# A change to a kernel

A Trainium2 kernel in raw Bass. Each change is traced through the code before it is run; then its result is given, and at the end why.

## The inputs

From the reference program:

~~~python
D_MODEL = 1024
BATCH = 1
SEQ = 1024
DEPTH = 1
BLOCK = 128
HEAD_DIM = 64
A_HEADS = 4
A_QK = 32
A_V = 2 * A_QK
B_QHEADS = 4
B_KVHEADS = 2
B_WINDOW = 128
C_PATTERNS = ((128, 1), (512, 4), (2048, 16))
C_HEADS = 4
D_HEADS = 4
D_TOPK_MAX = 256
IDX_HEADS = 8
IDX_DIM = 32
REL_BUCKETS = 32
REL_MAX_DIST = 2048
A_BIAS0 = 0
B_BIAS0 = A_BIAS0 + A_HEADS
C_BIAS0 = B_BIAS0 + B_QHEADS
D_BIAS0 = C_BIAS0 + len(C_PATTERNS) * C_HEADS
N_BIAS_HEADS = D_BIAS0 + D_HEADS
N_BRANCH = 4
BRANCH_WIDTH = 256
N_EXPERTS = 16
N_GROUPS = 4
EXPERTS_PER_GROUP = N_EXPERTS // N_GROUPS
TOP_K = 2
GROUP_SCORE_TOPK = 2
D_FF_EXPERT = 256
MOE_BLOCK = 128
DEEPNORM_ALPHA = (2 * DEPTH) ** 0.25
DEEPNORM_BETA = (8 * DEPTH) ** -0.25
IN_WIDTH = sum(w for _, w in IN_SPLITS)
kernel_name = 'hybrid_gated_four_mixer_deepnorm_moe'
_drawn_inputs = setup_inputs
def setup_inputs(seed: int = 0) -> dict:
    key = jax.random.key(seed)
    ks = jax.random.split(key, 21)
    L, D, E, F = DEPTH, D_MODEL, N_EXPERTS, D_FF_EXPERT
    def nrm(k, shape, s):
        return jax.random.normal(k, shape, jnp.float32) * s
    return {
        'x': nrm(ks[0], (BATCH, SEQ, D), 1.0),
        'c': nrm(ks[1], (BATCH, D), 1.0),
        'rel_table': nrm(ks[2], (REL_BUCKETS, N_BIAS_HEADS), 0.5),
        'w_router': nrm(ks[3], (D, E), D ** -0.5),
        'b_router': nrm(ks[4], (E,), 0.01),
        'w_ada': nrm(ks[5], (L, D, 6 * D), 0.1 * D ** -0.5),
        'b_ada': nrm(ks[6], (L, 6 * D), 0.01),
        'w_in': nrm(ks[7], (L, D, IN_WIDTH), D ** -0.5),
        'a_lambda_q': nrm(ks[8], (L, 2, A_QK), 0.1),
        'a_lambda_k': nrm(ks[9], (L, 2, A_QK), 0.1),
        'a_subln_g': 1.0 + nrm(ks[10], (L, A_V), 0.01),
        'b_sinks': nrm(ks[11], (L, B_QHEADS), 0.5),
        'w_branch': nrm(ks[12], (L, N_BRANCH, BRANCH_WIDTH, D), BRANCH_WIDTH ** -0.5),
        'w_out': nrm(ks[13], (L, D, D), DEEPNORM_BETA * D ** -0.5),
        'ln1_g': 1.0 + nrm(ks[14], (L, D), 0.01),
        'ln1_b': nrm(ks[15], (L, D), 0.01),
        'w_exp_gate': nrm(ks[16], (L, E, D, F), D ** -0.5),
        'w_exp_up': nrm(ks[17], (L, E, D, F), D ** -0.5),
        'w_exp_down': nrm(ks[18], (L, E, F, D), DEEPNORM_BETA * F ** -0.5),
        'ln2_g': 1.0 + nrm(ks[19], (L, D), 0.01),
        'ln2_b': nrm(ks[20], (L, D), 0.01),
    }
def setup_inputs(seed=0):
    import zlib
    import numpy as np
    out = dict(_drawn_inputs(seed))
    spreads = {}
    factors = {'a_subln_g': 7.229, 'b_sinks': 23.08, 'ln2_g': 32.247, 'ln2_b': 33.487}
    for name, (base, spread) in spreads.items():
        noise = np.random.default_rng([zlib.crc32(name.encode()), seed]).standard_normal(out[name].shape)
        drawn = base * np.exp(spread * noise) if base else spread * noise
        out[name] = __import__('jax').numpy.asarray(drawn.astype(out[name].dtype))
    for name, factor in factors.items():
        out[name] = (out[name] * factor).astype(out[name].dtype)
    return out
~~~

## The kernel

This version passes the check below. Parts that the changes do not touch are left out, as marked.

~~~python
import math
from contextlib import ExitStack
import numpy as np
import concourse.bass as bass
from concourse import mybir
F32 = mybir.dt.float32
ALU = mybir.AluOpType
ACT = mybir.ActivationFunctionType
AX = mybir.AxisListType
P = 128
D = 1024
S = 1024
KT = D // P
NT = S // P
HALF = 512
# ... lines 16 to 22 left out
TOPK = 256
# ... lines 24 to 29 left out
COL = {}
# ... lines 31 to 33 left out
TABLES = (("A", 0, 1024, 1023, 1, 1023), ("B", 4, 256, 255, 1, 127), ("C0", 8, 256, 255, 1, 128),
# ... lines 35 to 39 left out
TAB_W = _o
def table_constants():
    onehot = np.zeros((32, TAB_W), np.float32)
# ... lines 43 to 55 left out
    blockones = np.zeros((P, P), np.float32)
    blockones[:64, :64] = blockones[64:, 64:] = 1.0 / 64
    tri = np.where(np.arange(P)[None, :] <= np.arange(P)[:, None], 0.0, MASKED).astype(np.float32)
    iota = np.broadcast_to(np.arange(16, dtype=np.float32) - 99.0, (P, 16)).copy()
    p = np.arange(P, dtype=np.float32)
    return dict(before=(p[:, None] < p[None, :]).astype(np.float32), ones=np.ones((P, P), np.float32),
                iota_row=np.broadcast_to(p, (P, P)).copy(),
                token_id=(p[:, None] + P * np.arange(NT, dtype=np.float32)[None, :]), onehot=onehot, tabmask=mask, headsel=sel.reshape(4, 256), blockones=blockones,
                ident=np.eye(P, dtype=np.float32), causal=tri, iota=iota)
N_TAB = sum(-(-(x[2] + P) // HALF) for x in TABLES)
def build(nc, t, out, scratch):
    ctx = ExitStack()
    with ctx:
        def sb(name, shape, dt=F32):
            return ctx.enter_context(nc.sbuf_tensor(name, shape, dt))
        def sem(name):
            return ctx.enter_context(nc.semaphore(name))
        KB = 256
        uT_ = sb("uT", [P, KT, S])
        oT_ = sb("oT", [P, 4, 2, S])
        ring_ = sb("ring", [P, 2, KT * HALF])
        qkv_ = sb("qkv", [P, 32 * KB])
        strips_ = sb("strips", [P, 30 * KB])
        SR = sb("SR", [P, 4, S])
        PT = sb("PT", [P, 2, S])
        isel = sb("isel", [P, 4224])
        ident = sb("ident_sb", [P, P])
        causal = sb("causal_sb", [P, P])
        bones = sb("bones_sb", [P, P])
        hsel = sb("hsel_sb", [4, 2, P])
        iota = sb("iota_sb", [P, 16])
        badaT = sb("badaT", [P, 48])
        modT = sb("modT", [P, 48])
        cT = sb("cT", [P, 2, KT])
# ... lines 90 to 95 stand in the diff
        iw = sb("iw", [P, NT, 8])
        mx = sb("mx", [P, 224 + 8])
        negm = sb("negm", [P, 224 + 8])
        den = sb("den", [P, 224 + 8])
        rec = sb("rec", [P, 224 + 8])
        top8 = sb("top8", [P, 8])
        stats = sb("stats", [P, 2, 2, 6])
        mv = sb("mv", [P, 2, 2])
        sd = sb("sd", [P, 2])
        slot_idx = sb("slot_idx", [P, NB], mybir.dt.int32)
        slot_now = sb("slot_now", [P, 2], mybir.dt.int32)
        block_expert = sb("block_expert", [P, NB], mybir.dt.int32)
        block_new = sb("block_new", [P, NB], mybir.dt.int32)
        block_slot = sb("block_slot", [P, NB], mybir.dt.int32)
        dest_idx = sb("dest_idx", [P, 2 * NT], mybir.dt.int32)
        uT, oT = uT_, oT_
        ring = [ring_[:, i, :].rearrange("p (k n) -> p k n", k=KT) for i in range(2)]
# ... lines 113 to 117 left out
        xn = qkv_[:, 0:8 * S].rearrange("p (t n) -> p t n", t=NT)
        mrg = xn
        yacc = xn
        x1 = oT_[:, :, :, :].rearrange("p a b s -> p (a b) s")
        vT = uT_
        stripAD = strips_[:, 0:4 * S].rearrange("p (h s) -> p h s", h=4)
        stripB = strips_[:, 4 * S:5 * S].rearrange("p (h s) -> p h s", h=4)
        stripC = [strips_[:, 5 * S:6 * S].rearrange("p (h s) -> p h s", h=4),
# ... lines 126 to 130 left out
        psT = ctx.enter_context(nc.psum_tensor("psT", [P, S], F32))
        XG, XT, YB = (qkv_[:, 2 * i * S:2 * (i + 1) * S].rearrange("p (r s) -> p r s", r=2) for i in range(3))
        SIG, HN, HT = (qkv_[:, 6 * S + i * HALF:6 * S + (i + 1) * HALF].rearrange("p (r s) -> p r s", r=2) for i in range(3))
        before, ones, iota_row = (SR[:, 3, i * P:(i + 1) * P] for i in range(3))
        token_id = SR[:, 3, 3 * P:3 * P + NT]
        onehots = SR[:, 0:2, :].rearrange("p r s -> p (r s)")
        block_hot = SR[:, 2, 0:2 * NT * NB].rearrange("p (c b) -> p c b", b=NB)
        route = strips_[:, 6 * S:6 * S + 11 * P].rearrange("p (r t e) -> p r t e", r=11, t=NT)
        small = strips_[:, 6 * S + 11 * P:6 * S + 12 * P]
# ... lines 140 to 146 stand in the diff
        lam_sum = sem("lam_sum")
        lam_exp = sem("lam_exp")
        mod_sum = sem("mod_sum")
        mod_ready = sem("mod_ready")
# ... lines 151 to 157 stand in the diff
        relu_taken = sem("relu_taken")
        relu_used = sem("relu_used")
        biased = sem("biased")
        probs_ready = sem("probs_ready")
        diff_ready = sem("diff_ready")
        pT_ready, pT_copied = sem("pT_ready"), sem("pT_copied")
# ... lines 164 to 197 left out
        dve_step, act_step = sem("dve_step"), sem("act_step")
# ... lines 199 to 204 left out
        PROJ = {}
        WITH_ADA = ("C0", "C1", "C2", "A")
# ... lines 207 to 221 left out
        BASE = {"B": 0, "C0": 32, "C1": 64, "C2": 96, "A": 128, "D": 192}
# ... lines 223 to 252 left out
        def tile_tokens(ap, name, j):
            if name == "C1":
                return ap.rearrange("p (a r) -> p r a", r=4)[:, j // 2, (j % 2) * P:(j % 2) * P + P]
            if name == "C2":
                return ap.rearrange("p (a r) -> p r a", r=8)[:, j, :]
            return ap[:, j * P:(j + 1) * P]
        def half_in_order(dst, src, name, hf):
            if name in ("C1", "C2"):
                r = 4 if name == "C1" else 8
# ... lines 262 to 265 left out
        def rows_to_tokens(dst, src, name, hf):
            if name in ("C1", "C2"):
                r = 4 if name == "C1" else 8
# ... lines 269 to 271 left out
        RAW = {"A": 0, "B": 1, "C0": 2, "C1": 0, "C2": 3, "D": 3}
        def stand(eng, n):
            eng.drain().then_inc(phase, 1)
            eng.wait_ge(phase, 5 * n)
        picks = qkv_[:, 0:4 * S].rearrange("p (r s) -> p r s", r=4)
        ytmp = SR[:, 0:2, :]
        yout = qkv_[:, 4 * S:6 * S].rearrange("p (r s) -> p r s", r=2)
        picked = strips_[:, 6 * S + 7 * P:6 * S + 8 * P]
        earlier = PT[:, 1, 0:(NT + 1) * NE]
        topw, rank, blk, moved = (PT[:, 1, 2 * P + 2 * NT * i:2 * P + 2 * NT * (i + 1)] for i in range(4))
        blk_sum = PT[:, 1, 3 * P:3 * P + NB]
# ... lines 283 to 296 stand in the diff
        def blocks(eng, step_of):
            step_of(0, 0, 0)
            step_of(1, 1, 1)
            step_of(2, 0, 2)
            step_of(3, 1, 3)
            with eng.Fori(2, NB // 2) as i:
# ... lines 303 to 310 stand in the diff
            src = scratch["shifted"][h, 0:P * (TAB_W + P)].rearrange("(p n) -> p n", p=P)[:, c0:c0 + width]
            eng.dma_start(dst, src).then_inc(s, 16)
# ... lines 313 to 350 stand in the diff
            sp.wait_ge(gcols_out, 32)
            for r, src in enumerate((scratch["gates"][0:1, :], t["ln1_g"], t["ln1_b"],
                                     scratch["gates"][1:2, :], t["ln2_g"], t["ln2_b"])):
                sp.dma_start(rows[:, r, :], src.broadcast_to([P, D])).then_inc(rows_in, 16)
            for d in range(KT):
                if d >= 2:
                    sp.wait_ge(wb_used, d - 1)
                for b in range(4):
                    c0 = COL["gate"] + b * D + d * P
                    sp.dma_start(ring[d % 2][:, :, b * P:(b + 1) * P],
                                 w[:, c0:c0 + P].rearrange("(k p) n -> p k n", p=P)).then_inc(wb_in[d % 2], 16)
                    sp.dma_start(PT[:, d % 2, b * 256:(b + 1) * 256].rearrange("p (k n) -> p k n", k=2),
                                 t["w_branch"][0, b, :, d * P:(d + 1) * P].rearrange("(k p) n -> p k n", p=P)
                                 ).then_inc(wb_in[d % 2], 16)
            stand(sp, 2)
            for dst, name in ((before, "before"), (ones, "ones"), (iota_row, "iota_row"), (token_id, "token_id")):
                sp.dma_start(dst, t[name]).then_inc(moe_const_in, 16)
            for hf in range(2):
                sp.dma_start(ring[hf], t["w_out"][0][:, hf * HALF:(hf + 1) * HALF]
                             .rearrange("(k p) n -> p k n", p=P)).then_inc(wo_in, 16)
            for j in range(NT):
                if j >= 2:
                    sp.wait_ge(x1_ready, j - 1)
                    sp.dma_start(scratch["x1"][(j - 2) * P:(j - 1) * P, :], x1[:, j - 2, :]).then_inc(x1_out, 16)
                sp.dma_start(SR[:, j % 2, :], t["x"][0, j * P:(j + 1) * P, :]).then_inc(xr_in[j % 2], 16)
            for j in (NT - 2, NT - 1):
                sp.wait_ge(x1_ready, j + 1)
                sp.dma_start(scratch["x1"][j * P:(j + 1) * P, :], x1[:, j, :]).then_inc(x1_out, 16)
            stand(sp, 3)
            sp.dma_start(PT[:, 0, 0:P].rearrange("p (k e) -> p k e", k=KT),
# ... lines 381 to 383 left out
            sp.wait_ge(slots_ready, 1)
            def load_weights(b, r, least):
# ... lines 386 to 389 left out
                if refill(b):
                    sp.wait_ge(gu_ready, b - 1)
# ... lines 392 to 395 left out
                if refill(b):
                    sp.wait_ge(down_ready, b - 1)
                sp.dma_start(down_all[:, bass.ds(slot, 1), :].rearrange("p a (k n) -> p (a k) n", k=2),
                             t["w_exp_down"][0, bass.ds(e, 1), :, :].rearrange("e (k p) n -> p (e k) n", p=P),
                             cond=new).then_inc(e_in[r], 16)
            blocks(sp, load_weights)
            for j in range(NT):
                sp.wait_ge(fin_ready, j + 1)
                sp.dma_start(out[0, j * P:(j + 1) * P, :], yout[:, j % 2, :]).then_inc(out_done[j % 2], 16)
            for o in out_done:
                sp.wait_ge(o, 16 * NT // 2)
        @block.tensor
        def _(pe):
            mm = nc.tensor.matmul
            n_out = 0
# ... lines 411 to 414 left out
            n_ada = 0
            last_pt = {0: 0, 1: 0}
            def landed(n):
                pe.wait_ge(w_landed[n % 2], 16 * sum(len(chunks[i]) for i in range(n % 2, n + 1, 2)))
            def bank():
                if n_out >= 2:
                    pe.wait_ge(out_taken, n_out - 1)
                return pb[n_out % 2]
            def norm_bank():
# ... lines 424 to 435 stand in the diff
                for c in range(0, width + P, HALF):
                    wd = min(HALF, width + P - c)
                    if n >= 2:
                        pe.wait_ge(tab_taken, n - 1)
                    at = TAB_OFF[name] + c
                    mm(psS[n % 2][0:4, 0:wd], PT[0:32, 0, h0:h0 + 4], onehot[:, at:at + wd],
                       start=True, stop=True).then_inc(tab_ready, 1)
# ... lines 443 to 453 stand in the diff
                    o = bank()
                    for q in range(4):
                        last = nc.tensor.transpose(o[:, q * P:(q + 1) * P], xn[:, 4 * hf + q, k * P:(k + 1) * P], ident[:])
                    last.then_inc(out_ready, 1)
                    n_out += 1
            pe.wait_ge(out_taken, n_out)
            def project_T(n, cols, with_ada=False):
                nonlocal n_out, n_ada
                for c in range(cols):
                    for hf in range(2):
                        o = bank()
                        for k in range(KT):
                            last = mm(o[:], ring[n % 2][:, k, c * P:(c + 1) * P], uT[:, k, hf * HALF:(hf + 1) * HALF],
# ... lines 467 to 482 stand in the diff
                    o = bank()
                    for k in range(KT):
                        last = mm(o[:, 0:cols], tile_tokens(uT[:, k, :], name, j), ring[n % 2][:, k, at:at + cols],
                                  start=(k == 0), stop=(k == KT - 1))
                    last.then_inc(out_ready, 1)
                    n_out += 1
            landed(4)
            project_T(4, 3)
            project_V(4, "I", 8, 384)
            pe.drain().then_inc(w_used, 1)
            pe.wait_ge(out_taken, n_out)
            for j in range(2, NT):
                for h in range(8):
# ... lines 496 to 498 left out
                    for c in range(0, (j + 1) * P, HALF):
                        wd = min(HALF, (j + 1) * P - c)
                        last = mm(psS[s % 2][:, c:c + wd], qT[r:r + 32, h // 4, j * P:(j + 1) * P],
# ... lines 502 to 505 left out
            for name in ORDER:
                n = PROJ[name]
                landed(n)
                project_T(n, 2 + KCOLS[name], name in WITH_ADA)
                pe.drain().then_inc(w_used, 1)
                landed(n + 1)
                project_V(n + 1, name, VCOLS[name])
                pe.drain().then_inc(w_used, 1)
                pe.wait_ge(out_taken, n_out)
# ... lines 515 to 549 left out
                def weigh_values(i):
# ... lines 551 to 553 left out
                    pe.wait_ge(pT_copied, BANKS[BASE[name] + (2 * i if name == "A" else i)])
# ... lines 555 to 559 left out
                    last.then_inc(out_ready, 1)
# ... lines 561 to 569 left out
                pe.wait_ge(out_taken, n_out)
                if name in ("B", "D"):
                    pe.wait_ge(cols_ready, 1 if name == "B" else 3)
                    for pr in range(2):
                        for hf in range(2):
                            o = norm_bank()
                            for q in range(4):
                                c0 = (4 * (4 * hf + q) + 2 * pr) * 64
# ... lines 578 to 580 left out
                if name == "C2":
                    for g in range(3):
                        for stat in (mx, den):
                            for hf in range(2):
                                o = norm_bank()
                                for q in range(4):
                                    c0 = BASE[f"C{g}"] + 4 * (4 * hf + q)
# ... lines 588 to 597 left out
                if name == "A":
                    for i in range(4):
                        pe.wait_ge(sq_ready, i + 1)
                        mm(norm_bank(), bones[:], bm[:, i % 2, 0:HALF], start=True, stop=True).then_inc(norm_ready, 1)
# ... lines 602 to 606 left out
            for d in range(KT):
# ... lines 608 to 624 left out
                pe.drain().then_inc(wb_used, 1)
            stand(pe, 2)
            pe.wait_ge(wo_in, 32)
            def to_vT(j):
                nonlocal n_out
                pe.wait_ge(x1_ready, j + 1)
                for hf in range(2):
# ... lines 632 to 635 left out
                    last.then_inc(out_ready, 1)
# ... lines 637 to 649 left out
            pe.wait_ge(out_taken, n_out)
# ... lines 651 to 661 left out
            mm(pb[0][:, P:P + NE], ones, earlier[:, P:P + NE], start=True, stop=True).then_inc(ranks, 1)
# ... lines 663 to 691 left out
            def down(b, r, slot):
# ... lines 693 to 695 left out
                for c in range(2):
                    for f in range(2):
                        last = mm(psS[r][:, c * HALF:(c + 1) * HALF], HT[:, r, f * P:(f + 1) * P],
# ... lines 699 to 713 left out
        def _(act):
            fn = nc.scalar.activation
            n_out = n_self = n_pt = n_vT = 0
            def take(dst, src, scale=1.0, bias=None):
                nonlocal n_out
                act.wait_ge(out_ready, n_out + 1)
                if bias is None:
                    ins = fn(dst, src, ACT.Copy, scale=scale)
                else:
                    ins = fn(dst, src, ACT.Identity, scale=scale, bias=bias)
                ins.then_inc(out_taken, 1)
# ... lines 725 to 750 stand in the diff
                    take(dst[:, hf * HALF:(hf + 1) * HALF], nxt()[:])
            for j in range(NT):
                take(iw[:, j, :], nxt()[:, 0:8])
            s = 0
            for j in range(2, NT):
                for h in range(8):
                    act.wait_ge(scores_ready, s + 1)
                    if s >= 4:
                        act.wait_ge(relu_used, s - 3)
                    fn(SR[:, s % 4, 0:(j + 1) * P], psS[s % 2][:, 0:(j + 1) * P], ACT.Relu).then_inc(relu_taken, 1)
                    s += 1
            for name in ORDER:
                scale = (32 if name == "A" else 64) ** -0.5
                for c in range(2 + KCOLS[name]):
# ... lines 765 to 773 stand in the diff
                def exps(i):
                    h, j, k0, k1 = todo[i]
                    n = (k1 - k0) * P
                    for m in range(2 if name == "A" else 1):
                        a = BASE[name] + (2 * i + m if name == "A" else i)
                        act.wait_ge(biased, a + 1)
                        fn(SR[:, a % 4, 0:n], SR[:, a % 4, 0:n], ACT.Exp, bias=negm[:, a:a + 1],
                           accum_out=den[:, a:a + 1]).then_inc(probs_ready, 1)
                def copy_probs(i):
                    nonlocal n_pt
                    h, j, k0, k1 = todo[i]
                    u = ORDER.index(name) * 32 + i
                    if u >= 2 and i < 2:
                        pass
                    elif i >= 2:
                        act.wait_ge(out_ready, n_out)
                    for b, c in enumerate(range(k0, k1, 4)):
                        wd = (min(c + 4, k1) - c) * P
                        act.wait_ge(pT_ready, n_pt + 1)
                        fn(PT[:, u % 2, b * HALF:b * HALF + wd], psT[:, b * HALF:b * HALF + wd], ACT.Copy).then_inc(pT_copied, 1)
                        n_pt += 1
                def take_output(i):
                    h, j, k0, k1 = todo[i]
                    dst = tile_tokens(oT[:, RAW[name], h // 2, :], name, j)
                    take(dst[(h % 2) * 64:(h % 2) * 64 + 64], nxt()[0:64, 0:P])
# ... lines 799 to 809 left out
                if name == "C2":
                    for g in range(3):
                        act.wait_ge(shift_ready, g + 1)
                        fn(fac[g], fac[g], ACT.Exp).then_inc(shift_exp, 1)
                if name == "A":
                    for i in range(4):
                        act.wait_ge(ms_ready, i + 1)
                        fn(bm[:, i % 2, 0:HALF], bm[:, i % 2, 0:HALF], ACT.Sqrt, bias=epsc[:]).then_inc(rms_ready, 1)
            act.wait_ge(mod_ready, 2)
            for r, c0 in ((0, 16), (1, 40)):
                act.dma_start(scratch["gates"][r].rearrange("(k p) -> p k", p=P), modT[:, c0:c0 + 8],
                              allow_slow_non_contiguous=True).then_inc(gcols_out, 16)
            stand(act, 1)
            for n in range(4 * KT):
# ... lines 824 to 826 left out
                fn(SR[:, n % 4, :], psS[n % 2][:], ACT.Sigmoid).then_inc(sig_ready, 1)
            stand(act, 2)
            def take_vT(j):
                nonlocal n_out
                for hf in range(2):
                    act.wait_ge(out_ready, n_out + 1)
# ... lines 833 to 838 left out
            for j in range(NT):
                act.wait_ge(var_ready, j + 1)
                fn(sd[:, 0:1], mv[:, 0, 1:2], ACT.Sqrt, bias=epsc[:]).then_inc(sd_ready, 1)
# ... lines 842 to 847 left out
            fn(route[:, 0], route[:, 0], ACT.Exp).then_inc(logit_exp, 1)
            def take_rows(b, r, least):
# ... lines 850 to 852 left out
                for k in range(KT):
                    ins = fn(XT[:, r, k * P:(k + 1) * P], psT[:, k * P:(k + 1) * P], ACT.Identity,
                             scale=modT[:, 32 + k:33 + k], bias=modT[:, 24 + k:25 + k])
                ins.then_inc(xt_taken, 1)
            def store_results(b, r):
                act.wait_ge(yb_ready, b + 1)
                act.dma_start(scratch["yb"][bass.ds(b * P, P), :] if not isinstance(b, int) else
                              scratch["yb"][b * P:(b + 1) * P, :], YB[:, r, :]).then_inc(yb_out[r], 16)
            def act_block(b, r, least):
# ... lines 862 to 866 left out
                fn(SIG[:, r, :], pb[r][:, 0:FF], ACT.Sigmoid).then_inc(gsig_ready, 1)
# ... lines 868 to 870 left out
                fn(HT[:, r, :], pb[r][:, 0:FF], ACT.Copy).then_inc(ht_taken, 1)
                if least >= 1:
                    store_results(b - 1, 1 - r)
            take_rows(0, 0, 0)
            blocks(act, act_block)
            store_results(NB - 1, 0)
            for j in range(NT):
                act.wait_ge(var_ready, NT + j + 1)
# ... lines 879 to 884 stand in the diff
            pool.wait_ge(stripD_in, 64)
            n = 0
            for j in range(2, NT):
                pool.wait_ge(sel_ready, j - 1)
                for h in range(4):
                    if n >= 2:
                        pool.wait_ge(biased, BASE["D"] + 8 + n - 1)
                    elif n == 0:
# ... lines 893 to 895 left out
                    nc.gpsimd.tensor_tensor(bm[:, n % 2, 0:wd], stripAD[:, h, S - wd:S], idx_tile(j), ALU.add
# ... lines 897 to 903 left out
            def gather_rows(b, r, least):
# ... lines 905 to 909 left out
                pool.sem_inc(gather_go, 1)
                nc.gpsimd.indirect_dma_start(XG[:, r, :], None, scratch["x1"],
# ... lines 912 to 916 left out
            for c in range(2 * NT):
# ... lines 918 to 920 left out
                nc.gpsimd.indirect_dma_start(picks[:, c % 4, :], None, scratch["yb"],
# ... lines 922 to 924 left out
        def _(dve):
            v = nc.vector
            n_self = 0
            def step(ins):
                nonlocal n_self
                n_self += 1
# ... lines 931 to 943 stand in the diff
                    wd = min(HALF, width + P - c)
                    at = TAB_OFF[name] + c
                    dve.wait_ge(tab_ready, n + 1)
# ... lines 947 to 959 stand in the diff
                acc = idx_tile(j)
                wd = (j + 1) * P
                for h in range(8):
                    dve.wait_ge(relu_taken, s + 1)
                    if h == 0:
                        ins = v.tensor_scalar(acc, SR[:, s % 4, 0:wd], iw[:, j, 0:1], None, ALU.mult)
                    else:
                        ins = v.scalar_tensor_tensor(acc, SR[:, s % 4, 0:wd], iw[:, j, h:h + 1], acc, ALU.mult, ALU.add)
# ... lines 968 to 970 left out
                step(v.tensor_tensor(acc[:, j * P:], acc[:, j * P:], causal[:], ALU.add))
            def top_k(j, r0=0, r1=TOPK // 8):
                acc = idx_tile(j)
                for _ in range(r0, r1):
                    step(v.max(top8[:], acc))
                    step(v.match_replace(acc, top8[:], acc, TAKEN))
                if r1 == TOPK // 8:
                    v.tensor_scalar(acc, acc, TAKEN, MASKED, ALU.not_equal, ALU.mult).then_inc(sel_ready, 1)
            n_norm = n_diff = 0
            def norm_src():
                nonlocal n_norm
# ... lines 982 to 991 stand in the diff
                    dve.wait_ge(stripAD_in, 64)
                if name == "D":
                    step(v.tensor_tensor(modT[:, 16:48], modT[:, 16:48], badaT[:, 16:48], ALU.add))
                    for c0 in (16, 32):
                        step(v.tensor_scalar(modT[:, c0:c0 + 8], modT[:, c0:c0 + 8], 1.0, None, ALU.add))
                    v.tensor_scalar(modT[:, 40:48], modT[:, 40:48], 1.0, None, ALU.add).then_inc(mod_ready, 1)
                    dve.wait_ge(stripD_in, 64)
                for i, (h, j, k0, k1) in enumerate(units(name)):
                    wd = (k1 - k0) * P
                    maps = 2 if name == "A" else 1
                    for m in range(maps):
# ... lines 1003 to 1006 left out
                        if name == "D" and j >= 2:
                            n = 4 * (j - 2) + h
                            dve.wait_ge(bm_ready, n + 1)
                            bias = bm[:, n % 2, 0:wd]
                        else:
                            bias = bias_strip(name, h, wd)
                        v.tensor_tensor_reduce(out=SR[:, a % 4, 0:wd], in0=psS[a % 2][:, 0:wd], in1=bias, scale=1.0,
                                               scalar=sink[:, h:h + 1] if name == "B" else LOWEST,
                                               op0=ALU.add, op1=ALU.max, accum_out=mx[:, a:a + 1]).then_inc(scores_taken, 1)
# ... lines 1016 to 1022 stand in the diff
                        for q in ([i - 1] if i else []) + ([31] if i == 31 else []):
                            hh, jj = q % 4, q // 4
                            wq = (jj + 1) * P
                            a0 = BASE["A"] + 2 * q
                            dve.wait_ge(probs_ready, a0 + 2)
                            step(v.reciprocal(rec[:, a0:a0 + 2], den[:, a0:a0 + 2]))
                            step(v.tensor_tensor(rec[:, a0 + 1:a0 + 2], rec[:, a0 + 1:a0 + 2], lam[:, 3:4], ALU.mult))
                            s0, s1 = a0 % 4, (a0 + 1) % 4
                            step(v.tensor_scalar(SR[:, s1, 0:wq], SR[:, s1, 0:wq], rec[:, a0 + 1:a0 + 2], None, ALU.mult))
                            v.scalar_tensor_tensor(SR[:, s0, 0:wq], SR[:, s0, 0:wq], rec[:, a0:a0 + 1], SR[:, s1, 0:wq],
                                                   ALU.mult, ALU.add).then_inc(diff_ready, 1)
                if name in ("B", "D"):
                    a0 = BASE[name]
                    dve.wait_ge(probs_ready, a0 + 32)
                    if name == "B":
                        dve.wait_ge(sink_exp, 1)
                        step(v.tensor_tensor(den[:, 0:32], den[:, 0:32], rec[:, 0:32], ALU.add))
                    step(v.reciprocal(rec[:, a0:a0 + 32], den[:, a0:a0 + 32]))
                    dve.wait_ge(pT_ready, BANKS[a0 + 31])
                    v.tensor_copy(bcols.rearrange("p (c n) -> p c n", n=64),
                                  rec[:, a0:a0 + 32].unsqueeze(2).broadcast_to([P, 32, 64])).then_inc(cols_ready, 1)
                    for pr in range(2):
                        for hf in range(2):
                            o = oT[:, RAW[name], pr, hf * HALF:(hf + 1) * HALF]
                            v.tensor_tensor(o, norm_src(), o, ALU.mult).then_inc(norm_taken, 1)
                if name == "C2":
                    for g in range(3):
                        for st in (fac[g], fden[g]):
                            for hf in range(2):
                                dst, src = rows_to_tokens(st, norm_src()[0:4, :], f"C{g}", hf)
# ... lines 1053 to 1070 left out
                    for g in range(3):
                        for pr in range(2):
                            for hf in range(2):
                                o = oT[:, RAW[f"C{g}"], pr, hf * HALF:(hf + 1) * HALF]
                                v.tensor_tensor(o, norm_src(), o, ALU.mult).then_inc(norm_taken, 1)
# ... lines 1076 to 1079 left out
                    dve.sem_inc(sum_done, 1)
                if name == "A":
                    for i in range(4):
                        if i == 0:
                            dve.wait_ge(out_taken, OUTS["A"])
                        o = oT[:, 0, i // 2, (i % 2) * HALF:(i % 2 + 1) * HALF]
                        v.tensor_tensor(bm[:, i % 2, 0:HALF], o, o, ALU.mult).then_inc(sq_ready, 1)
                        v.tensor_copy(bm[:, i % 2, 0:HALF], norm_src()).then_inc(norm_taken, 1)
                        dve.wait_ge(norm_taken, n_norm)
                        dve.sem_inc(ms_ready, 1)
# ... lines 1090 to 1092 left out
                    dve.sem_inc(sum_done, 1)
# ... lines 1094 to 1107 left out
            def layer_norm(dst, tmp, r, n):
# ... lines 1109 to 1112 left out
                dve.sem_inc(var_ready, 1)
# ... lines 1114 to 1120 left out
            for j in range(NT):
                dve.wait_ge(y_ready, j + 1)
                v.tensor_tensor(tmp, psS[j % 2][:], rows[:, 0, :], ALU.mult).then_inc(y_taken, 1)
# ... lines 1124 to 1136 left out
            dve.sem_inc(logit_max, 1)
# ... lines 1138 to 1235 left out
            def dve_block(b, r, least):
                dve.wait_ge(gsig_ready, b + 1)
                v.tensor_tensor(SIG[:, r, :], pb[r][:, 0:FF], SIG[:, r, :], ALU.mult).then_inc(silu_ready, 1)
# ... lines 1239 to 1241 left out
                v.tensor_tensor(HN[:, r, :], pb[r][:, FF:2 * FF], SIG[:, r, :], ALU.mult).then_inc(h_ready, 1)
# ... lines 1243 to 1246 left out
            for j in range(NT):
# ... lines 1248 to 1252 left out
                v.scalar_tensor_tensor(y, picks[:, q + 1, :], topw[:, 8 + j:9 + j], y, ALU.mult, ALU.add).then_inc(y_added, 1)
# ... lines 1254 to 1262 left out
def kernel(**inputs):
# ... lines 1264 to 1271 left out
    scratch = {"gtab": nc.dram_tensor("gtab", (4, TAB_W), F32, kind="Internal").ap(),
               "shifted": nc.dram_tensor("shifted", (4, P * (TAB_W + P + 1)), F32, kind="Internal").ap(),
               "x1": nc.dram_tensor("x1_rows", (S, D), F32, kind="Internal").ap(),
               "yb": nc.dram_tensor("block_results", (NB * P, D), F32, kind="Internal").ap(),
               "gates": nc.dram_tensor("gate_rows", (2, D), F32, kind="Internal").ap()}
# ... lines 1277 to 1279 left out
~~~

## The check

Each version is built for the chip and then run in the instruction-level simulator with its race detector on. The run must end, and the outputs must be finite and agree with the reference within bounds. A version can fail by a data race, a semaphore race, a deadlock, NaN or inf, wrong values, a read of memory that it has not written, or a refusal by the build. The simulator fills memory that was never written with NaN and refuses most reads of bytes that still belong to an earlier tile.

## Change 1, to the kernel above

~~~diff
--- before.py
+++ after.py
@@ -90,6 +90,7 @@
         lamq = sb("lamq", [32, 2, 2])
         lam = sb("lam", [P, 4])
         subg = sb("subg", [P, 1])
+        ones_col = sb("ones_col", [P, 1])
         sink = sb("sink", [P, 4])
         epsc = sb("epsc", [P, 1])
         lamw = sb("lamw", [P, 4])
@@ -140,7 +141,11 @@
         pair = [(psT[:, 0:HALF], psT[:, HALF:S]), (pb[0][:], pb[1][:])]
         const_in = sem("const_in")
         x_in = sem("x_in")
+        piece_step, piece_summed = sem("piece_step"), sem("piece_summed")
+        vecs_in, vecs_T, c_ready = sem("vecs_in"), sem("vecs_T"), sem("c_ready")
         w_landed = [sem("w_landed0"), sem("w_landed1")]
+        ada_used = sem("ada_used")
+        ada_summed = sem("ada_summed")
         w_used = sem("w_used")
         cond_ready = sem("cond_ready")
         lam_ops = sem("lam_ops")
@@ -151,7 +156,7 @@
         out_ready, out_taken = sem("out_ready"), sem("out_taken")
         tab_ready, tab_taken, tab_out = sem("tab_ready"), sem("tab_taken"), sem("tab_out")
         stripD_in = sem("stripD_in")
-        ada_in = sem("ada_in")
+        ada_in = [sem("ada_in0"), sem("ada_in1")]
         shifted_out = sem("shifted_out")
         strip_in, stripAD_in = sem("strip_in"), sem("stripAD_in")
         scores_ready, scores_taken = sem("scores_ready"), sem("scores_taken")
@@ -283,14 +288,16 @@
         blk_new = PT[:, 1, 3 * P + 32:3 * P + 32 + NB]
         blk_tmp = PT[:, 1, 3 * P + 64:3 * P + 64 + NB]
         blk_cmp = PT[:, 1, HALF:HALF + NB * NE].rearrange("p (b e) -> p b e", e=NE)
-        ada_w = PT[:, :, :].rearrange("p r (k n) -> p (r k) n", n=256)
+        ada_acc = oT_[:, 0, :, :].rearrange("p a s -> p (a s)")
+        ada_w = [PT[:, i, :].rearrange("p (k n) -> p k n", n=P) for i in range(2)]
         onehot = SR[0:32, :, :].rearrange("p r s -> p (r s)")[:, 0:TAB_W]
         relt = PT[0:32, 0, 0:24]
         bcols = SR[:, 0:2, :].rearrange("p r (c n) -> p (r c n)", n=64)
         fac = [SR[0:4, g, :] for g in range(3)]
         fmax = SR[0:4, 3, :]
         fden = [PT[0:4, 0, :], PT[0:4, 1, :], bm[0:4, 0, :]]
-        N_CONST = 15
+        N_CONST = 12
+        vecs = PT[0:56, 1, HALF:HALF + P]
         down_all = isel[:, 0:4 * S].rearrange("p (r n) -> p r n", r=2)
         def refill(b):
             return not isinstance(b, int) or b >= 2
@@ -303,8 +310,8 @@
                 step_of(i * 2, 0, 2)
                 step_of(i * 2 + 1, 1, 3)
             step_of(NB - 1, 0, NB - 1)
-        OUTS = {"A": 16 + 6 + NT + 16 + 5 * (8 + NT + 32)}
-        ADA_AT = {name: 16 + 6 + NT + 4 * i + (i + 1) * (8 + NT + 32) for i, name in enumerate(WITH_ADA)}
+        OUTS = {"A": 16 + 6 + NT + 32 + 5 * (8 + NT + 32)}
+        ADA_AT = {name: 16 + 6 + NT + 8 * i + (i + 1) * (8 + NT + 32) for i, name in enumerate(WITH_ADA)}
         def strip(eng, dst, name, h, s):
             width = {x[0]: x[2] for x in TABLES}[name]
             c0 = TAB_OFF[name] + P - 1
@@ -313,38 +320,41 @@
         block = ctx.enter_context(nc.Block())
         @block.sync
         def _(sp):
-            for a, b in ((ident[:], t["ident"]), (causal[:], t["causal"]), (bones[:], t["blockones"]),
-                         (hsel[:], t["headsel"].rearrange("h (a p) -> h a p", a=2)), (iota[:], t["iota"]),
-                         (onehot, t["onehot"]), (relt, t["rel_table"]),
-                         (isel[0:4, 0:TAB_W], t["tabmask"]),
-                         (cT[:, 0, :], t["c"][0].rearrange("(k p) -> p k", p=P)),
-                         (badaT[:], t["b_ada"][0].rearrange("(k p) -> p k", p=P)),
-                         (lamq[:, 0, :], t["a_lambda_q"][0].rearrange("m d -> d m")),
-                         (lamq[:, 1, :], t["a_lambda_k"][0].rearrange("m d -> d m")),
-                         (subg[0:64, :], t["a_subln_g"][0].rearrange("(d a) -> d a", a=1)),
-                         (subg[64:128, :], t["a_subln_g"][0].rearrange("(d a) -> d a", a=1)),
-                         (sink[:], t["b_sinks"][0:1, :].broadcast_to([P, 4]))):
-                sp.dma_start(a, b, allow_slow_non_contiguous=True).then_inc(const_in, 16)
             def chunk(n):
-                if n >= 2:
-                    sp.wait_ge(w_used, n - 1)
+                if 2 <= n < 6:
+                    sp.wait_ge(ada_used, n - 1)
+                elif n >= 6:
+                    sp.wait_ge(w_used, n - 5)
                 for src, c0, wd, at in chunks[n]:
                     sp.dma_start(ring[n % 2][:, :, at:at + wd],
                                  src[:, c0:c0 + wd].rearrange("(k p) n -> p k n", p=P)).then_inc(w_landed[n % 2], 16)
             chunk(0)
             chunk(1)
-            for j in range(NT):
-                sp.dma_start(xn[:, j, :], t["x"][0, j * P:(j + 1) * P, :]).then_inc(x_in, 16)
-            for n in range(2, PROJ["C0"] + 2):
+            for n in range(2, 5):
+                chunk(n)
+            sp.wait_ge(tab_taken, N_TAB)
+            sp.dma_start(scratch["gtab"], isel[0:4, 0:TAB_W]).then_inc(tab_out, 16)
+            sp.wait_ge(tab_out, 16)
+            for h in range(4):
+                sp.dma_start(scratch["shifted"][h, 0:P * (TAB_W + P + 1)].rearrange("(p n) -> p n", p=P)[:, 0:TAB_W],
+                             scratch["gtab"][h:h + 1, :].broadcast_to([P, TAB_W])).then_inc(shifted_out, 16)
+            chunk(5)
+            sp.wait_ge(shifted_out, 64)
+            for h in range(4):
+                strip(sp, stripB[:, h, :], "B", h, strip_in)
+                for g in range(3):
+                    strip(sp, stripC[g][:, h, :], f"C{g}", h, strip_in)
+                strip(sp, stripAD[:, h, :], "A", h, stripAD_in)
+            for n in range(6, PROJ["C0"] + 2):
                 chunk(n)
             for i, name in enumerate(WITH_ADA):
-                for c in range(4):
-                    sp.wait_ge(out_ready, ADA_AT[name] + 3 * c)
-                    if name == "A" and c == 0:
+                for m in range(8):
+                    sp.wait_ge(out_ready, ADA_AT[name] + max(0, 2 * m - 2))
+                    if name == "A" and m == 0:
                         sp.wait_ge(norm_taken, 4 + 24)
-                    c0 = 2 * D + (4 * i + c) * 256
-                    sp.dma_start(ada_w, t["w_ada"][0][:, c0:c0 + 256].rearrange("(k p) n -> p k n", p=P)
-                                 ).then_inc(ada_in, 16)
+                    c0 = 2 * D + (8 * i + m) * P
+                    sp.dma_start(ada_w[m % 2], t["w_ada"][0][:, c0:c0 + P].rearrange("(k p) n -> p k n", p=P)
+                                 ).then_inc(ada_in[m % 2], 16)
                 for n in range(PROJ[name] + 2, PROJ[name] + 4):
                     chunk(n)
             stand(sp, 1)
@@ -424,12 +434,8 @@
                 if n_norm >= 2:
                     pe.wait_ge(norm_taken, n_norm - 1)
                 return psT[:, (n_norm % 2) * HALF:(n_norm % 2 + 1) * HALF]
-            def mod_columns(o, n):
-                for m in range(4):
-                    for k in range(KT):
-                        last = mm(o[:, m:m + 1], ring[n % 2][:, k, m * P:(m + 1) * P],
-                                  cT[:, 1, k:k + 1], start=(k == 0), stop=(k == KT - 1))
-                return last
+            pe.wait_ge(vecs_in, 48)
+            nc.tensor.transpose(psT[:, 0:56], vecs, ident[0:56, 0:56]).then_inc(vecs_T, 1)
             pe.wait_ge(const_in, 16 * N_CONST)
             n = 0
             for name, h0, width, *_ in TABLES:
@@ -443,11 +449,11 @@
                     n += 1
             pe.wait_ge(lam_ops, 1)
             mm(psT[:, HALF:HALF + 2], PT[0:32, 1, 0:P], PT[0:32, 1, P:P + 2], start=True, stop=True).then_inc(lam_sum, 1)
-            pe.wait_ge(cond_ready, 1)
-            for c in range(4):
-                landed(c)
-                mod_columns(psT[:, 4 * c:4 * c + 4], c).then_inc(w_used, 1)
-            pe.drain().then_inc(mod_sum, 1)
+            for m in range(2 * KT):
+                if m % 4 == 0:
+                    pe.wait_ge(ada_summed, m // 4 + 1)
+                last = mm(psT[:, m:m + 1], ada_acc[:, m * P:(m + 1) * P], ones_col[:], start=True, stop=True)
+            last.then_inc(mod_sum, 1)
             pe.wait_ge(x_in, 16 * NT)
             for k in range(KT):
                 for hf in range(2):
@@ -467,16 +473,12 @@
                                       start=(k == 0), stop=(k == KT - 1))
                         last.then_inc(out_ready, 1)
                         n_out += 1
-                    if with_ada:
-                        pe.wait_ge(ada_in, 16 * (n_ada + 1))
-                        o = bank()
-                        for m in range(2):
-                            for k in range(KT):
-                                last = mm(o[:, m:m + 1], ada_w[:, k, m * P:(m + 1) * P], cT[:, 1, k:k + 1],
-                                          start=(k == 0), stop=(k == KT - 1))
-                        last.then_inc(out_ready, 1)
-                        n_out += 1
-                        n_ada += 1
+                        if with_ada:
+                            i = n_ada % 2
+                            pe.wait_ge(piece_summed, n_ada + 1)
+                            mm(bank()[:, 0:1], ada_w[i][:, 0, :], ones_col[:], start=True, stop=True).then_inc(out_ready, 1)
+                            n_out += 1
+                            n_ada += 1
             def project_V(n, name, cols, at=0):
                 nonlocal n_out
                 for j in range(NT):
@@ -725,26 +727,28 @@
                 n_out += 1
             def nxt():
                 return pb[n_out % 2]
-            act.wait_ge(const_in, 16 * N_CONST)
+            act.dma_start(vecs[0:48, :], t["b_ada"][0].rearrange("(k p) -> k p", p=P)).then_inc(vecs_in, 16)
+            act.dma_start(vecs[48:56, :], t["c"][0].rearrange("(k p) -> k p", p=P)).then_inc(vecs_in, 16)
+            act.dma_start(ident[:], t["ident"]).then_inc(vecs_in, 16)
+            for a, b in ((lamq[:, 0, :], t["a_lambda_q"][0].rearrange("m d -> d m")),
+                         (lamq[:, 1, :], t["a_lambda_k"][0].rearrange("m d -> d m")),
+                         (onehot, t["onehot"]), (relt, t["rel_table"]), (isel[0:4, 0:TAB_W], t["tabmask"]),
+                         (causal[:], t["causal"]), (bones[:], t["blockones"]),
+                         (hsel[:], t["headsel"].rearrange("h (a p) -> h a p", a=2)), (iota[:], t["iota"]),
+                         (subg[0:64, :], t["a_subln_g"][0].rearrange("(d a) -> d a", a=1)),
+                         (subg[64:128, :], t["a_subln_g"][0].rearrange("(d a) -> d a", a=1)),
+                         (sink[:], t["b_sinks"][0:1, :].broadcast_to([P, 4]))):
+                act.dma_start(a, b, allow_slow_non_contiguous=True).then_inc(const_in, 16)
+            for j in range(NT):
+                act.dma_start(xn[:, j, :], t["x"][0, j * P:(j + 1) * P, :]).then_inc(x_in, 16)
+            act.wait_ge(c_ready, 1)
             fn(cT[:, 1, :], cT[:, 0, :], ACT.Exp, scale=-1.0).then_inc(act_step, 1)
-            act.wait_ge(lam_sum, 1)
-            fn(lam[:, 0:2], psT[:, HALF:HALF + 2], ACT.Exp).then_inc(lam_exp, 1)
             act.wait_ge(mod_ready, 1)
             for k in range(KT):
                 for hf in range(2):
                     take(uT[:, k, hf * HALF:(hf + 1) * HALF], nxt()[:], scale=modT[:, 8 + k:9 + k], bias=modT[:, k:k + 1])
-            act.wait_ge(tab_taken, N_TAB)
-            act.dma_start(scratch["gtab"], isel[0:4, 0:TAB_W]).then_inc(tab_out, 16)
-            act.wait_ge(tab_out, 16)
-            for h in range(4):
-                act.dma_start(scratch["shifted"][h, 0:P * (TAB_W + P + 1)].rearrange("(p n) -> p n", p=P)[:, 0:TAB_W],
-                             scratch["gtab"][h:h + 1, :].broadcast_to([P, TAB_W])).then_inc(shifted_out, 16)
-            act.wait_ge(shifted_out, 64)
-            for h in range(4):
-                strip(act, stripB[:, h, :], "B", h, strip_in)
-                for g in range(3):
-                    strip(act, stripC[g][:, h, :], f"C{g}", h, strip_in)
-                strip(act, stripAD[:, h, :], "A", h, stripAD_in)
+            act.wait_ge(lam_sum, 1)
+            fn(lam[:, 0:2], psT[:, HALF:HALF + 2], ACT.Exp).then_inc(lam_exp, 1)
             for c in range(3):
                 for hf in range(2):
                     dst = qT[:, c, :] if c < 2 else ikT
@@ -765,9 +769,9 @@
                     for hf in range(2):
                         dst, src = half_in_order(qT[:, c, :] if c < 2 else kT[:, c - 2, :], nxt()[:], name, hf)
                         take(dst, src, scale=scale if c < 2 else 1.0)
-                    if name in WITH_ADA:
-                        c0 = 16 + 8 * WITH_ADA.index(name) + 2 * c
-                        take(modT[:, c0:c0 + 2], nxt()[:, 0:2])
+                        if name in WITH_ADA:
+                            c0 = 16 + 8 * WITH_ADA.index(name) + 2 * c + hf
+                            take(modT[:, c0:c0 + 1], nxt()[:, 0:1])
                 for j in range(NT):
                     take(V[:, j, 0:VCOLS[name]], nxt()[:, 0:VCOLS[name]])
                 todo = list(units(name))
@@ -879,6 +883,16 @@
                 fn(sd[:, 0:1], mv[:, 0, 1:2], ACT.Sqrt, bias=epsc[:]).then_inc(sd_ready, 1)
         @block.gpsimd
         def _(pool):
+            pool.wait_ge(cond_ready, 1)
+            for m in range(32):
+                piece = ada_w[m % 2]
+                pool.wait_ge(ada_in[m % 2], 16 * (m // 2 + 1))
+                nc.gpsimd.tensor_tensor(piece, piece, cT[:, 1, :].unsqueeze(2).broadcast_to([P, KT, P]), ALU.mult
+                                        ).then_inc(piece_step, 1)
+                for i, n in enumerate((4, 2, 1)):
+                    pool.wait_ge(piece_step, 3 * m + i + 1)
+                    nc.gpsimd.tensor_tensor(piece[:, 0:n, :], piece[:, 0:n, :], piece[:, n:2 * n, :], ALU.add
+                                            ).then_inc(piece_step if n > 1 else piece_summed, 1)
             pool.wait_ge(a_biased, 1)
             for h in range(4):
                 strip(pool, stripAD[:, h, :], "D", h, stripD_in)
@@ -931,13 +945,25 @@
                 ins.then_inc(dve_step, 1)
                 dve.wait_ge(dve_step, n_self)
             v.memset(epsc[:], EPS)
-            dve.wait_ge(const_in, 16 * N_CONST)
-            v.memset(PT[0:32, 1, 0:P], 1.0)
-            v.tensor_tensor(PT[0:32, 1, P:P + 2], lamq[:, 0, :], lamq[:, 1, :], ALU.mult).then_inc(lam_ops, 1)
+            v.memset(ones_col[:], 1.0)
+            dve.wait_ge(vecs_T, 1)
+            v.tensor_copy(badaT[:], psT[:, 0:48])
+            v.tensor_copy(cT[:, 0, :], psT[:, 48:56]).then_inc(c_ready, 1)
             dve.wait_ge(act_step, 1)
             step(v.tensor_scalar(cT[:, 1, :], cT[:, 1, :], 1.0, None, ALU.add))
             step(v.reciprocal(cT[:, 1, :], cT[:, 1, :]))
             v.tensor_tensor(cT[:, 1, :], cT[:, 1, :], cT[:, 0, :], ALU.mult).then_inc(cond_ready, 1)
+            for n in range(4):
+                acc = ada_acc[:, n * HALF:(n + 1) * HALF]
+                dve.wait_ge(w_landed[n % 2], 16 * (n // 2 + 1))
+                step(v.tensor_scalar(acc, ring[n % 2][:, 0, :], cT[:, 1, 0:1], None, ALU.mult))
+                for k in range(1, KT):
+                    step(v.scalar_tensor_tensor(acc, ring[n % 2][:, k, :], cT[:, 1, k:k + 1], acc, ALU.mult, ALU.add))
+                dve.sem_inc(ada_used, 1)
+                dve.sem_inc(ada_summed, 1)
+            dve.wait_ge(const_in, 16 * N_CONST)
+            v.memset(PT[0:32, 1, 0:P], 1.0)
+            v.tensor_tensor(PT[0:32, 1, P:P + 2], lamq[:, 0, :], lamq[:, 1, :], ALU.mult).then_inc(lam_ops, 1)
             n = 0
             for name, h0, width, *_ in TABLES:
                 for c in range(0, width + P, HALF):
@@ -947,13 +973,13 @@
                     v.tensor_tensor(isel[0:4, at:at + wd], psS[n % 2][0:4, 0:wd], isel[0:4, at:at + wd], ALU.add
                                     ).then_inc(tab_taken, 1)
                     n += 1
+            dve.wait_ge(mod_sum, 1)
+            step(v.tensor_tensor(modT[:, 0:16], psT[:, 0:16], badaT[:, 0:16], ALU.add))
+            v.tensor_scalar(modT[:, 8:16], modT[:, 8:16], 1.0, None, ALU.add).then_inc(mod_ready, 1)
             dve.wait_ge(lam_exp, 1)
             step(v.tensor_tensor(lam[:, 2:3], lam[:, 1:2], lam[:, 0:1], ALU.subtract))
             step(v.tensor_scalar(lam[:, 3:4], lam[:, 2:3], -LAM0, None, ALU.add))
             step(v.tensor_scalar(subg[:], subg[:], 1.0 - LAM0, None, ALU.mult))
-            dve.wait_ge(mod_sum, 1)
-            step(v.tensor_tensor(modT[:, 0:16], psT[:, 0:16], badaT[:, 0:16], ALU.add))
-            v.tensor_scalar(modT[:, 8:16], modT[:, 8:16], 1.0, None, ALU.add).then_inc(mod_ready, 1)
             dve.wait_ge(tab_out, 16)
             s = 0
             for j in range(2, NT):
@@ -982,10 +1008,10 @@
                 dve.wait_ge(norm_ready, n_norm + 1)
                 n_norm += 1
                 return psT[:, ((n_norm - 1) % 2) * HALF:((n_norm - 1) % 2 + 1) * HALF]
-            TOPS = {"B": (), "C0": (2, 3), "C1": (4,), "C2": (5,), "A": (6,), "D": ()}
+            TOPS = {"B": ((2,), (3, 0, 16)), "C0": ((3, 16), (4,)), "C1": ((5,),), "C2": ((6,),), "A": ((7,),), "D": ()}
             for name in ORDER:
-                for j in TOPS[name]:
-                    top_k(j)
+                for part in TOPS[name]:
+                    top_k(*part)
                 if name == "B":
                     dve.wait_ge(strip_in, 16 * 16)
                 if name == "A":
@@ -1016,7 +1042,6 @@
                         dve.wait_ge(scores_taken, a + 1)
                         v.tensor_scalar(negm[:, a:a + 1], mx[:, a:a + 1], -1.0, None, ALU.mult).then_inc(biased, 1)
                     if name == "A":
-                        top_k(NT - 1, i, i + 1)
                         if i == 31:
                             dve.wait_ge(biased, a + 1)
                             dve.sem_inc(a_biased, 1)
~~~

### Trace

1. The hunks in the diff's order.
 - Buffers: `ones_col` [P,1] is added, 4 bytes per partition.
 - Semaphores: `piece_step`, `piece_summed`, `vecs_in`, `vecs_T`, `c_ready`, `ada_used`, `ada_summed` are added, and `ada_in` becomes a pair.
 - Views: `ada_acc` is `oT_[:, 0]`, `ada_w` is two PT rows, `vecs` is `PT[0:56, 1, 512:640]`, and `N_CONST` becomes 12.
 - Counts: `OUTS` and `ADA_AT` go from 4 to 8 extra outputs per name.
 - SP: constants leave, chunk waits change, the gtab, shifted and strip DMAs arrive, and ada pieces are 128 columns wide.
 - PE: `vecs` is transposed into psT bank 0, modulation is 16 one-column matmuls, and each projection half under `with_ada` gets an ada matmul.
 - ACT: constant and x DMAs arrive, the gtab work leaves, the lambda Exp moves after the uT takes, and modT takes become one column wide.
 - Pool: a 32-piece multiply and add tree is added.
 - DVE: copies from psT, a weighted sum of ring chunks, a reordered prologue and a new TOPS schedule.

2. The start. ACT sends three DMAs on `vecs_in`, and PE waits for 48 before `nc.tensor.transpose(psT[:, 0:56], vecs, ident[0:56, 0:56])`. All 56 rows and the identity are therefore written. The output fits bank 0. DVE waits `vecs_T` and copies columns 0:48 to `badaT` and 48:56 to `cT[:, 0, :]`. Column 48+k at partition p is c[128k+p], the old layout. ACT waits `c_ready`, so its Exp reads landed data.

3. Constants. The ACT list has two lamq, onehot, relt, tabmask, causal, bones, hsel, iota, two subg and sink, which is 12 and equals `N_CONST`. `vecs` occupies 512:640 of PT row 1. The memset and product for lambda use 0:130 of that row, and relt is in row 0. These do not overlap.

4. The ring. Can chunk n+2 overwrite a chunk still being summed? Chunks 2, 3, 4 and 5 wait `ada_used` 1 to 4, and DVE raises it after a `step` wait on the last k. Chunk 6 waits `w_used` 1, which PE gives after chunk 4's projection; chunk 7 waits 2. DVE waits for 16 then 32 on each `w_landed`. The definition of `chunks` is left out; one DMA for each of the first four is consistent with the old 512-column use. No early overwrite is visible.

5. The DVE prologue itself. The sequence is:
 `step(v.reciprocal(cT[:, 1, :], cT[:, 1, :]))`
 `v.tensor_tensor(cT[:, 1, :], cT[:, 1, :], cT[:, 0, :], ALU.mult).then_inc(cond_ready, 1)`
 and then, for n=0, `dve.wait_ge(w_landed[0], 16)` and `step(v.tensor_scalar(acc, ring[0][:, 0, :], cT[:, 1, 0:1], None, ALU.mult))`.
 Is the product's write ordered before this read? The product is not wrapped in `step`, so `dve_step` stays at 2 and DVE does not wait on it. It raises `cond_ready`, and the only printed wait on that semaphore is `pool.wait_ge(cond_ready, 1)`. Formerly PE waited on it and DVE never read `cT[:, 1]` afterwards.

6. Could `w_landed[0]` supply the order by another road? Chunk 0 is issued by SP first, with no wait since n < 2. Its increments come from the DMA and depend on nothing DVE did. The wait may be met long before the product starts.

7. Could one engine's program order be enough? The Trainium skill's VectorE page states that the drain between vector operations does not make a same-engine read-after-write safe. It names the very case of a [P,1] operand read by the next instruction as its per-partition scalar, measured stale without a semaphore. Here no vector instruction stands between product and reader; the wait between them is a sequencer instruction. The kernel elsewhere puts a wait after such a write, as in `dve.wait_ge(scores_taken, a + 1)` before `mx` is read. The write of `cT[:, 1, :]` and the read of `cT[:, 1, 0:1]` are thus unordered.

8. The rest of the sum. For k=1 to 7, each `scalar_tensor_tensor` on `acc` is stepped, so accumulation is ordered. From k=1 on, the stepped k=0 completion also places the product behind it. `badaT` was copied without an increment of its own, but many later DVE completions are awaited before `modT[:, 0:16]` reads it. `ones_col` is likewise written long before `ada_summed`.

9. PE modulation. `ada_acc` has 2048 columns, 16 pieces of 128. At m=0, 4, 8 and 12 PE waits `ada_summed` 1 to 4. It overwrites psT columns 0:16, which DVE copied before its first `ada_summed`. Each column is a single start/stop matmul; clearing the bank's bits leaves the other columns' data. Lambda goes to column 512, the other bank.

10. A cycle in the prologue? DVE needs chunks 0 to 3, which SP issues on `ada_used`; it then feeds lambda, the tables and `mod_ready`. PE tables need DVE's `tab_taken`, which comes after its sums and needs no later PE work. SP's gtab follows chunk 4. ACT takes 16 uT halves after `mod_ready`, then does lambda; DVE waits `lam_exp` after raising `mod_ready`. No cycle.

11. Ada pieces. C0 has four columns and two halves, giving eight pieces. Piece m=2 reloads buffer 0 after out_ready reaches AT+2, the count that m=0's matmul gives; m=3 waits AT+4, and m=7 waits AT+12, which is m=5's matmul. Each reload follows its last reader. For C0, AT is 30+40=70, the count before its first projection.

12. Pool. For m=0 the multiply gives `piece_step` 1, the adds of 4 and 2 wait 1 and 2 and give 2 and 3, and the last waits 3 and raises `piece_summed`. For m=31 the waits are 94, 95, 96, and the last add raises 32. All operands are SBUF, legal for GpSimd. ACT's modT columns run 16+8i+2c+hf, 16 to 47, each once.

13. TOPS. Tile 3 runs rounds 0 to 16 in B and 16 to 32 in C0, with `sel_ready` only at the end. The order 2, 3, 4, 5, 6, 7 is kept, and tile 7 finishes before the A units.

14. Weighing. Layouts, counts and buffer reuse close. The one open place is step 5: DVE reads the fresh silu of c as a scalar with no wait on its write. It stands on every schedule, early in the run, and a race detector should report it before any value is compared. The forecast is a data race on `cT[:, 1, :]`; the remaining doubt is whether the detector reports two accesses of one engine.

Verdict before the run: it fails with a data race (chance of passing: 13 in 100).

### Result

The version failed with a data race.

~~~text
RaceCondition: Single-core race (core 0)
READ(cT) without proper synchronization with prior op WRITE(cT) which is DVE instruction #7, but this READ is only synchronized with DVE instructions through #6.
Prior Instruction I-9241 : DVE TensorTensor wait:S[dve_step]>=2 out=[dt.float32@cT_set+8:[[16, 128], [1, 8]]] in=[dt.float32@cT_set+8:[[16, 128], [1, 8]], dt.float32@cT_set:[[16, 128], [1, 8]]] op=AluOpType.mult  update:S[cond_ready]++1
Current Instruction I-9243 : DVE TensorScalarPtr wait:S[w_landed0]>=16 out=[dt.float32@oT_set:[[8192, 128], [1, 512]]] in=[dt.float32@ring_set:[[8192, 128], [1, 512]], dt.float32@cT_set+8:[[16, 128], [1, 1]]] op0=AluOpType.mult reverse0=False op1=AluOpType.bypass reverse1=False apply_transpose=False is_tensor_scalar_addr=False is_scalar_tensor_tensor=False is_tensor_tensor_scan=False negate_second_output=False  update:S[dve_step]++1
~~~

## Trying a fix

Step 5 found it: DVE instruction #7 is the product with `cond_ready`, `S[dve_step]>=2` covers only through #6, and the read of `cT` at +8 waits on `w_landed0` alone. DVE needs its own wait on `cond_ready`; no printed sibling shares the slip.

~~~diff
--- before.py
+++ after.py
@@ -954,4 +954,5 @@
             step(v.reciprocal(cT[:, 1, :], cT[:, 1, :]))
             v.tensor_tensor(cT[:, 1, :], cT[:, 1, :], cT[:, 0, :], ALU.mult).then_inc(cond_ready, 1)
+            dve.wait_ge(cond_ready, 1)
             for n in range(4):
                 acc = ada_acc[:, n * HALF:(n + 1) * HALF]
~~~

The wait places the product's completion before every scalar read of `cT[:, 1]`. `cond_ready` rises once, by that product, so neither DVE's wait nor Pool's can be starved, and no count, buffer or cycle changes. The run stopped early, so a later fault may have been hidden: the ada pieces sharing `PT`, the moved strip DMAs, or a left-out view that overlaps `ada_acc`. The printed handshakes close, which leaves a moderate doubt. Chance of passing: 80 in 100.

The patched version passed the check.

The run confirms that the added wait on `cond_ready` removes the reported race and that no further fault shows in the simulator; the patched version was not run on a chip. It cures the fault, since DVE now waits for the product's own completion. It gives up only the chance for DVE to start the first weighted sum before that completion, which was never safe. No other printed place needs mending.

## Why change 1 failed

The deciding rule is on the Trainium skill's VectorE page: the drain between vector operations does not make a same-engine read-after-write safe, and a [P,1] result of `tensor_reduce` read as the next operation's scalar was measured stale without a semaphore.

Before the change the product's printed consumer was PE, behind `pe.wait_ge(cond_ready, 1)`. A chip is exposed too, though a late weight DMA may hide it; the failing version was not run on one.

The trace in hindsight. The forecast was right, and by the real cause. Steps 5 to 7 decided it, and the message settles step 14's doubt about two accesses of one engine. The patched version's pass agrees with them.

Step 11 is false in "AT is 30+40=70": 8 + NT + 32 is 48 with NT = 8, so `ADA_AT` for C0 is 30 + 48 = 78. The reload spacing it argued, AT+2, AT+4 and AT+12, holds.

Step 10 is false where it has SP issue chunks 0 to 3 on `ada_used`: under `if 2 <= n < 6` only chunks 2 and 3 of these wait on it, and chunks 0 and 1 are issued without a wait. Its finding of no cycle holds.

Step 4 rested on the left-out definition of `chunks`.

To carry over. When work moves to the engine that produced its operand, check that this engine waits on the producer's completion, or on an increment that is itself ordered after it, or has an explicit drain between the two. A semaphore that only another engine awaits, with no signal back, or a wait on an unrelated DMA, gives a vector read-after-write no order.
